# A change to a kernel

A Trainium2 kernel in Tile. Each change is traced through the code before it is run; then its result is given, and at the end why.

## The inputs

From the reference program:

~~~python
D_MODEL = 2048
BATCH = 1
SEQ = 256
DEPTH = 2
N_MIXERS = 2
N_SSD_LAYERS = (DEPTH + 1) // 2
N_DSA_LAYERS = DEPTH // 2
DN_ALPHA = (2.0 * DEPTH) ** 0.25
DN_BETA = (8.0 * DEPTH) ** -0.25
LN_EPS = 1e-5
RMS_EPS = 1e-6
SSD_EXPAND = 2
SSD_D_INNER = SSD_EXPAND * D_MODEL
SSD_HEAD_DIM = 64
SSD_N_HEADS = SSD_D_INNER // SSD_HEAD_DIM
SSD_N_GROUPS = 8
SSD_HEADS_PER_GROUP = SSD_N_HEADS // SSD_N_GROUPS
SSD_D_STATE = 128
SSD_D_CONV = 4
SSD_CHUNK = 256
SSD_CONV_DIM = SSD_D_INNER + 2 * SSD_N_GROUPS * SSD_D_STATE
SSD_IN_DIM = SSD_D_INNER + SSD_CONV_DIM + SSD_N_HEADS
SSD_NORM_GROUP = SSD_D_INNER // SSD_N_GROUPS
DSA_N_HEADS = 32
DSA_HEAD_DIM = 128
DSA_WIDTH = DSA_N_HEADS * DSA_HEAD_DIM
DSA_Q_RANK = 512
DSA_KV_RANK = 256
IDX_N_HEADS = 16
IDX_HEAD_DIM = 64
IDX_TOPK = 256
Q_BLOCK = 128
DSA_IN_DIM = DSA_Q_RANK + DSA_KV_RANK + IDX_HEAD_DIM + IDX_N_HEADS + DSA_WIDTH
kernel_name = 'hybrid_ssd_dsa_deepnorm'
~~~

The reference program's inputs, by name, type and shape:

~~~text
x: float32 [1, 256, 2048]
ssd_w_in: float32 [1, 2048, 10304]
ssd_conv_w: float32 [1, 4, 6144]
ssd_conv_b: float32 [1, 6144]
ssd_dt_bias: float32 [1, 64]
ssd_a_log: float32 [1, 64]
ssd_d_skip: float32 [1, 64]
ssd_norm_g: float32 [1, 4096]
ssd_w_out: float32 [1, 4096, 2048]
dsa_w_in: float32 [1, 2048, 4944]
dsa_q_norm_g: float32 [1, 512]
dsa_kv_norm_g: float32 [1, 256]
dsa_w_uq: float32 [1, 512, 4096]
dsa_w_uk: float32 [1, 32, 256, 128]
dsa_w_uv: float32 [1, 32, 256, 128]
dsa_w_idx_q: float32 [1, 512, 1024]
dsa_w_out: float32 [1, 4096, 2048]
ln_g: float32 [2, 2048]
ln_b: float32 [2, 2048]
~~~

## The kernel

This version passes the check below. Parts that the changes do not touch are left out, as marked.

~~~python
import math
from contextlib import ExitStack
import concourse.bass as bass
import concourse.tile as tile
from concourse import mybir
from concourse.masks import make_identity
from concourse._compat import with_exitstack
F32 = mybir.dt.float32
F32R = mybir.dt.float32r
I32 = mybir.dt.int32
AF = mybir.ActivationFunctionType
ALU = mybir.AluOpType
PSUM = bass.MemoryType.PSUM
P = 128
T = 256
D = 2048
KT = D // P
NG = 8
NH1 = 64
NH2 = 32
NIX = 16
ALPHA = 4.0 ** 0.25
LN_EPS = 1e-5
RMS_EPS = 1e-6
ATT_SCALE = 128.0 ** -0.5
BIG = 1.5e38
GONE = -3.4e38
MAGIC = 1597463007.0
S2 = 0.375 ** 0.2
S1 = -(S2 / 2) ** (1 / 3)
MAGIC1 = MAGIC + math.log2(-S1) * 2.0 ** 23 - 2.0 ** 31
PC_CONV = 0
PC_NORM = 240
PC_SKIP = 272
PC_LNG = 304
PC_LNB = 320
PC_QG = 336
PC_KVG = 340
PC_N = 342
RAW = 4
SPLIT = 4
DT_AT = 4
ON_ACT = 1
EARLY = 8
HELD = 6
LAST = 8
AHEAD = 2
MOVING, STILL, KEYS, TWO = range(4)
class Unit:
    def __init__(self, src, width, pe, use):
        self.src, self.width, self.pe, self.use = src, width, pe, use
class Stream:
    def __init__(self, nc, wraw, whi, wlo):
        self.nc, self.wraw, self.whi, self.wlo = nc, wraw, whi, wlo
        self.units, self.starts, self.active, self.behind = [], {}, [], []
        self.raws, self.parts, self.halfway = {}, {}, {}
        self.pos = self.ready = 0
        self.limit = 1 << 30
        self.homes = {}
        self.wide = 0
        self.extra = {}
    def add(self, src, width, pe, use):
        self.units.append(Unit(src, width, pe, use))
        return len(self.units) - 1
    def side(self, i, gen, behind=False):
        self.starts.setdefault(i, []).append((behind, gen))
    def load(self, i):
        if i < len(self.units):
            u = self.units[i]
            r = self.wraw.tile([P, 1024], F32, tag="raw", name=f"raw{i}")
            dst = r[:, :u.width]
            if len(u.src.shape) == 3:
                dst = dst.rearrange("p (b c) -> p b c", b=u.src.shape[1])
            self.nc.sync.dma_start(dst, u.src)
            self.raws[i] = r
    def convert_halves(self, i):
        r = self.raws.pop(i)
        h, l = self.parts[i] = self.places(i)
        for k in range(2):
            c = slice(k * 512, (k + 1) * 512)
            self.nc.scalar.activation(h[:, c], r[:, c], AF.Copy)
            self.nc.vector.tensor_sub(l[:, c], r[:, c], h[:, c].bitcast(F32))
        self.ready += 1
    def convert(self, i, eng, later=False):
        if i < len(self.units):
            u = self.units[i]
            r = self.raws.pop(i)
            h, l = self.places(i)
            r = r[:, :u.width]
            if u.use in (KEYS, TWO):
                r = r.rearrange("p (a b) -> p a b", a=2)
            self.nc.scalar.activation(h, r, AF.Copy)
            self.halfway[i] = l, r, h.bitcast(F32)
            self.parts[i] = (h, l)
        if not later:
            self.finish(i, eng)
    def places(self, i):
        u = self.units[i]
        if i in self.homes:
            pool, o = self.homes[i]
            t = [pool.tile([P, 1088], F32R, tag=k, name=f"{k}{i}") for k in ("hi", "lo")]
        else:
            o = 16 if u.use == STILL else 0
            t = [pool.tile([P, 1088], F32R, tag=k, name=f"{k}{i}")
                 for pool, k in ((self.whi, "hi"), (self.wlo, "lo"))]
        if u.use == KEYS:
            return [a[:, 32:1056].rearrange("p (a b) -> p a b", a=2) for a in t]
        if u.use == TWO:
            return [a[:, o + 16:o + 720].rearrange("p (a b) -> p a b", a=2)[:, :, 0:336] for a in t]
        return [a[:, o:o + u.width] for a in t]
    def finish(self, i, eng):
        if i in self.halfway:
            eng.tensor_sub(*self.halfway.pop(i))
        self.load(i + RAW)
    def start(self, i):
        assert i == self.ready
        self.convert(i, None, later=True)
        self.ready += 1
    def convert_to(self, end, eng=None):
        while self.ready < min(end, self.limit):
            self.convert(self.ready, eng or self.nc.vector)
            self.ready += 1
    def run(self, end):
        while self.pos < end:
            i = self.pos
            self.convert_to(i + SPLIT)
            self.wide = self.extra.get(i, self.wide)
            self.units[i].pe(*self.parts.pop(i))
            for behind, (fn, *a) in self.starts.pop(i, []):
                (self.behind if behind else self.active).append(fn(*a))
            self.active = [g for g in self.active if next(g, self) is not self]
            self.behind = [g for g in self.behind if next(g, self) is not self]
            self.pos += 1
    def drain(self):
        for g in self.active + self.behind:
            for _ in g:
                pass
        self.active, self.behind = [], []
@with_exitstack
def trunk_kernel(ctx: ExitStack, tc: tile.TileContext, x, xt, w1, wdt, dtp, prm, wo1,
                 wkv, wcq, wix, wg, wab, wo2, lnr, out):
    nc = tc.nc
    ctx.enter_context(tc.manual_schedule())
    cpool = ctx.enter_context(tc.tile_pool(name="cpool", bufs=1))
    big = ctx.enter_context(tc.tile_pool(name="big", bufs=1))
    wraw = ctx.enter_context(tc.tile_pool(name="wraw", bufs=RAW))
    whi = ctx.enter_context(tc.tile_pool(name="whi", bufs=SPLIT))
    wlo = ctx.enter_context(tc.tile_pool(name="wlo", bufs=SPLIT))
    dram = ctx.enter_context(tc.tile_pool(name="dram", bufs=1, space=bass.MemoryType.DRAM))
    p_acc = ctx.enter_context(tc.tile_pool(name="p_acc", bufs=3, space=PSUM))
    p_y = ctx.enter_context(tc.tile_pool(name="p_y", bufs=2, space=PSUM))
    p_m = ctx.enter_context(tc.tile_pool(name="p_m", bufs=2, space=PSUM))
    p_s = ctx.enter_context(tc.tile_pool(name="p_s", bufs=1, space=PSUM))
    st = Stream(nc, wraw, whi, wlo)
    v = nc.vector
    def acc_tile(name):
        return p_acc.tile([P, 512], F32, tag="acc", name=name)
    def y_tile(name):
        return p_y.tile([P, 512], F32, tag="y", name=name)
    def m_tile(name):
        return p_m.tile([P, 512], F32, tag="m", name=name)
    def s_tile(name):
        return p_s.tile([P, 512], F32, tag="s", name=name)
    xT = big.tile([P, KT, 2 * T], F32R, tag="A", name="xT")
    scr = big.tile([P, 8192], F32, tag="C", name="scr")
    xr = scr[:, 0:4096].rearrange("p (k t) -> p k t", k=KT)
    w_dt = scr[:, 4096:5120].rearrange("p (k c) -> p k c", k=KT)
    par = cpool.tile([P, PC_N], F32, tag="par", name="par")
    convh = par[:, PC_CONV:PC_CONV + 240]
    dtb = cpool.tile([P, 2], F32, tag="dtb", name="dtb")
    ident = cpool.tile([P, P], F32, tag="ident", name="ident")
    make_identity(nc, ident)
    cmask = cpool.tile([P, 384], F32, tag="cmask", name="cmask")
    nc.gpsimd.memset(cmask, 1.0)
    for a, w in ((0, 256), (256, 128)):
        nc.gpsimd.affine_select(out=cmask[:, a:a + w], in_=cmask[:, a:a + w], pattern=[[1, w]],
                                compare_op=ALU.is_ge, fill=0.0, base=0, channel_multiplier=-1)
    yg = [big.tile([P, KT, 2 * T], F32R, tag="B", name="yg0"), None]
    def rsqrt(pool, dst, val, n, w, tag):
        t = pool.tile([n, w], F32, tag=tag, name=tag)
        v.tensor_scalar(dst.bitcast(I32), val.bitcast(I32), -0.5, MAGIC, op0=ALU.mult,
                        op1=ALU.add)
        for k in range(3):
            v.tensor_mul(t, dst, dst)
            v.scalar_tensor_tensor(t, t, -0.5, val, op0=ALU.mult, op1=ALU.mult)
            v.scalar_tensor_tensor(dst, t, 1.5, dst, op0=ALU.add, op1=ALU.mult)
    def rsqrt1_steps(dst, val, t):
        v.tensor_scalar(dst.bitcast(I32), val.bitcast(I32), -0.5, MAGIC1, op0=ALU.mult,
                        op1=ALU.add)
        yield
        v.tensor_scalar(t, dst, dst, val, op0=ALU.mult, op1=ALU.mult)
# ... lines 192 to 199 left out
    def now(gen):
        for _ in gen:
            pass
    ssd = ExitStack()
    sp1 = ssd.enter_context(tc.tile_pool(name="sp1", bufs=1))
    sp2 = ssd.enter_context(tc.tile_pool(name="sp2", bufs=2))
    sp3 = ssd.enter_context(tc.tile_pool(name="sp3", bufs=3))
    selr = sp1.tile([P, 2, P], F32R, tag="selr", name="selr")
    sel = selr.bitcast(F32)
    nc.gpsimd.tensor_scalar(selr, ident.unsqueeze(1).broadcast_to([P, 2, P]), 0.0, 0.0,
                            op0=ALU.mult, op1=ALU.add)
    for k in range(2):
        nc.gpsimd.tensor_scalar(selr[:, k, k:k + 1], ident[:, 0:1], 0.0, 1.0 / 512.0,
                                op0=ALU.mult, op1=ALU.add)
    acs_d = dram.tile([NH1, T], F32, tag="acs_d", name="acs_d")
    dtk = sp1.tile([P, 2, NH1], F32, tag="dtk", name="dtk")
    ask = sp1.tile([P, 2, NH1], F32, tag="ask", name="ask")
    p_dt = y_tile("p_dt")
    def small(k, n=P):
        return scr[:, 5120 + P * k:5120 + P * k + n]
    def dt_steps():
# ... lines 221 to 246 left out
        v.tensor_tensor_scan(acs, da, da, 0.0, ALU.add, ALU.bypass)
        nc.gpsimd.dma_start(acs_d, acs)
        yield
        yield
        st.wide = 16
        pt = m_tile("p_dtt")
        nc.tensor.transpose(pt[:, 0:P], dtT, ident)
        for h in range(2):
            o = P + h * NH1
            nc.tensor.transpose(pt[:, o:o + NH1], acs[:, h * P:(h + 1) * P],
                                ident[0:NH1, 0:NH1])
        yield
        v.tensor_copy(dtk.rearrange("p a b -> p (a b)"), pt[:, 0:128])
        v.tensor_copy(ask.rearrange("p a b -> p (a b)"), pt[:, 128:256])
        yield
        yg[1] = big.tile([P, KT, 2 * T], F32R, tag="C", name="yg1")
# ... lines 263 to 281 left out
    def times_x(cell, ks, w, c, kt, first=False, last=False):
        for j, k in enumerate(ks):
            n, st.wide = T + st.wide, 0
            nc.tensor.matmul(cell["ps"][:, 0:n], w[:, k * P:(k + 1) * P],
                             xcell[0][:, kt + j, c * T:c * T + n], start=first and j == 0,
                             stop=last and j == len(ks) - 1, skip_group_check=True)
    def stream_both(q):
        def pe(h, l):
            for b, cell in enumerate(two):
                if q == 0:
                    cell["ps"] = acc_tile(f"acc_two{b}")
                ks = range(4 * b, 4 * b + 4)
                times_x(cell, ks, h, 0, 4 * q, first=q == 0)
                times_x(cell, ks, h, 1, 4 * q)
                times_x(cell, ks, l, 0, 4 * q)
        return pe
# ... lines 298 to 315 left out
    G = [dict() for _ in range(NG)]
    MS = {}
    def conv_steps(g, kind, ci, cc, cell):
        ps = cell["ps"][:, 0:T]
        acc = sp3.tile([P, T], F32, tag="cacc", name=f"ca{cc}")
        def w(k):
            return convh[:, cc * 5 + k:cc * 5 + k + 1]
        nc.scalar.activation(acc, ps, AF.Identity, scale=w(3), bias=w(4))
# ... lines 324 to 329 left out
        if kind == "x":
            dst = sp2.tile([P, T], F32, tag="xs", name=f"xs{g}_{ci}", bufs=12)
        else:
            dst = sp1.tile([P, T], F32, tag=kind, name=f"{kind}{g}")
        nc.scalar.activation(dst, acc, AF.Tanh)
        yield
        v.scalar_tensor_tensor(dst, dst, 1.0, acc, op0=ALU.add, op1=ALU.mult)
        G[g][(kind, ci)] = dst
        yield
    def z_steps(g, ci, cell):
        ps = cell["ps"][:, 0:T]
        zs = sp2.tile([P, T], F32, tag="zs", name=f"zs{g}_{ci}", bufs=4)
        nc.scalar.activation(zs, ps, AF.Tanh, scale=0.5)
        yield
        v.scalar_tensor_tensor(zs, zs, 1.0, ps, op0=ALU.add, op1=ALU.mult)
        G[g][("z", ci)] = zs
        yield
    def cb_steps(g):
        pm = m_tile(f"cb{g}")
        b, c = G[g][("B", 0)], G[g][("C", 0)]
        nc.tensor.matmul(pm[:, 0:256], b[:, 0:P], c, start=True, stop=True)
        nc.tensor.matmul(pm[:, 256:384], b[:, P:T], c[:, P:T], start=True, stop=True)
        yield
        cm = sp2.tile([P, 384], F32, tag="cbm", name=f"cbm{g}")
        v.tensor_mul(cm, pm[:, 0:384], cmask)
        G[g]["cbm"] = cm
        yield
    def abc_steps(g, c):
        h = g * 8 + 2 * c
        a = sp3.tile([P, 2, T], F32, tag="abc", name=f"abc{h}")
        nc.gpsimd.dma_start(a, acs_d[h:h + 2, :].rearrange("(o h) t -> o h t", o=1)
                            .broadcast_to([P, 2, T]))
        G[g][("abc", c)] = a
        yield
    def m_steps(g, c):
        a = G[g].pop(("abc", c))
        es = []
        for k in range(2):
            hh = g * 8 + 2 * c + k
            e = sp3.tile([P, 384], F32, tag="E", name=f"E{hh}")
# ... lines 370 to 382 left out
        for k, e in enumerate(es):
            hh = g * 8 + 2 * c + k
            m = sp2.tile([P, 384], F32, tag="M", name=f"M{hh}", bufs=4)
# ... lines 386 to 389 left out
    def xst_steps(g, half):
        xsT = sp2.tile([P, 2, 2, P], F32, tag="xsT", name=f"xsT{g}_{half}")
        st.wide = 96 if g == half == 0 else 0
        pm = m_tile(f"pxs{g}_{half}")
        for c in (0, 1):
            for s in (0, 1):
                o = (2 * s + c) * P
                nc.tensor.transpose(pm[:, o:o + P],
                                    G[g][("x", 2 * half + c)][:, s * P:(s + 1) * P], ident)
        yield
        h0 = g * 8 + 4 * half
# ... lines 401 to 405 left out
    def y_steps(g, half):
        st.wide = 96
        py = y_tile(f"y{g}_{half}")
        xsT = G[g][("xsT", half)]
        ms = [G[g].pop(("M", 2 * half + c)) for c in (0, 1)]
        for c in (0, 1):
            for s in (0, 1):
# ... lines 413 to 420 left out
        for c, vt in enumerate(vts):
            j = PC_SKIP + g * 4 + 2 * half + c
            v.scalar_tensor_tensor(vt, vt, par[:, j:j + 1], py[:, c * T:(c + 1) * T],
                                   op0=ALU.mult, op1=ALU.add)
            v.tensor_mul(vt, vt, G[g].pop(("z", 2 * half + c)))
        yield
        sqs = [sp2.tile([P, T], F32, tag="sq", name=f"sq{g}_{2 * half + c}", bufs=3)
# ... lines 428 to 431 left out
        if half == 0:
            nc.gpsimd.tensor_add(sqs[1], sqs[1], sqs[0])
            G[g]["sq"] = sqs[1]
            return
        for sq in sqs:
            nc.gpsimd.tensor_add(sq, sq, G[g].pop("sq"))
            G[g]["sq"] = sq
        yield
        if g < NG - 2:
            two = [sp1.tile([P, T], F32R, tag=f"sq{t}", name=f"sq{t}{g}") for t in "hl"]
            nc.scalar.activation(two[0], sq, AF.Copy)
            nc.gpsimd.tensor_sub(two[1], sq, two[0].bitcast(F32))
        yield
        b, k = divmod(g, 2)
# ... lines 446 to 455 left out
    def norm_steps(b):
        ms = sp1.tile([2, T], F32, tag="ms", name=f"msv{b}")
        nc.scalar.activation(ms, MS[b][0:2, 0:T], AF.Copy)
        md, rd = (dram.tile([2, T], F32, tag=t, name=f"{t}{b}") for t in ("ms_d", "rs_d"))
        nc.gpsimd.dma_start(md, ms)
        col = sp1.tile([P, 4], F32, tag="col", name=f"col{b}")
        rcl = sp1.tile([P, 4], F32, tag="rcl", name=f"rcl{b}")
        nc.gpsimd.dma_start(col, md.rearrange("g (q j) -> (g q) j", j=4))
        yield
        yield
        yield
        v.tensor_scalar_add(col, col, 4.0 * RMS_EPS)
        rsqrt(sp1, rcl, col, P, 4, "rq")
        nc.gpsimd.dma_start(rd.rearrange("g (q j) -> (g q) j", j=4), rcl)
        rb = sp1.tile([P, 2, T], F32, tag="rb", name=f"rbs{b}")
        nc.gpsimd.dma_start(rb, rd.rearrange("(o g) t -> o g t", o=1).broadcast_to([P, 2, T]))
        yield
        yield
        yield
        fts = {}
        for c in range(10):
            if c > 1:
                cc = 8 * b + c - 2
                dst = yg[cc // 16][:, cc % 16, :]
                v.tensor_sub(dst[:, T:2 * T], fts.pop(c - 2), dst[:, 0:T].bitcast(F32))
            if 0 < c < 9:
                cc = 8 * b + c - 1
                nc.scalar.activation(yg[cc // 16][:, cc % 16, 0:T], fts[c - 1], AF.Copy)
            if c < 8:
                g, cc = 2 * b + c // 4, 8 * b + c
                ft = fts[c] = sp3.tile([P, T], F32, tag="yf", name=f"yf{cc}")
                v.scalar_tensor_tensor(ft, G[g].pop(("x", c % 4)),
                                       par[:, PC_NORM + cc:PC_NORM + cc + 1],
                                       rb[:, c // 4, :], op0=ALU.mult, op1=ALU.mult)
            yield
# ... lines 491 to 518 left out
        def mm(n, kb, h, l, half, part=None, cols=(0, 512), first=0):
            c0, c1 = cols
            ps = cells[n]["ps"][half][:, c0:c1] if part is None else part
            for k in range(2):
                kk = kb * 2 + k
                a = act[kk // 16][:, kk % 16, :]
                ah = a[:, half * P:(half + 1) * P]
                al = a[:, T + half * P:T + (half + 1) * P]
                hs, ls = h[:, k * 512 + c0:k * 512 + c1], l[:, k * 512 + c0:k * 512 + c1]
                nc.tensor.matmul(ps, ah, hs, start=(kk == 2 * first), stop=False)
                nc.tensor.matmul(ps, ah, ls, start=False, stop=False)
                nc.tensor.matmul(ps, al, hs, start=False, stop=(kk == 31))
        held = []
        def unit(n, kb):
            def pe(h, l):
                if kb == 0:
                    mk = (acc_tile, y_tile)[n % 2]
                    cells[n]["ps"] = [mk(f"{name}{n}_{j}") for j in range(2)]
                mm(n, kb, h, l, 0)
                if n == 3 and kb >= 16 - hold:
                    held.append((n, kb, h, l))
                    if kb == 15:
                        tail(cells[n], held, mm)
                else:
                    mm(n, kb, h, l, 1)
# ... lines 544 to 556 left out
    L = {}
    def residual(n, half, cell):
        cs = slice(n * 512, (n + 1) * 512)
        rr = L["r"][:, half, cs]
        v.scalar_tensor_tensor(rr, L["x"][:, half, cs], ALPHA, cell["ps"][half],
                               op0=ALU.mult, op1=ALU.add)
        for k in range(2):
            v.bn_stats(L["st"][:, half, 2 * n + k, :], rr[:, k * T:(k + 1) * T])
        yield
# ... lines 566 to 585 left out
    def load_x(a, b):
        nc.sync.dma_start(xr[:, a:b, :], xt[:, a:b, :])
    def split_x(a, b):
        nc.scalar.activation(xT[:, a:b, 0:T], xr[:, a:b, :], AF.Copy)
        v.tensor_sub(xT[:, a:b, T:2 * T], xr[:, a:b, :], xT[:, a:b, 0:T].bitcast(F32))
    def times_dt(a, b):
        for kt in range(a, b):
            for h in range(2):
                nc.tensor.matmul(p_dt[h * NH1:(h + 1) * NH1, 0:P], w_dt[:, kt, :],
                                 xr[:, kt, h * P:(h + 1) * P], start=(kt == 0),
                                 stop=(kt == KT - 1), skip_group_check=True)
# ... lines 597 to 599 left out
    def zeros(n):
        for _ in range(n):
            nc.tensor.matmul(p_y0[:, 0:256], zero[:, 0:P], zero[:, 0:256], start=True, stop=True)
    p_y0 = y_tile("zeros")
    zeros(6)
    for i in range(4):
        load_x(4 * i, 4 * i + 4)
        if i < 3:
            st.load(i)
    nc.sync.dma_start(w_dt, wdt)
    st.load(3)
    nc.sync.dma_start(par, prm)
    for h in (0, NH1):
        nc.sync.dma_start(dtb[h:h + NH1, :], dtp)
    split_x(0, 2)
    split_x(2, 4)
# ... lines 616 to 633 left out
    d1 = ctx.enter_context(tc.tile_pool(name="d1", bufs=1))
    between = ExitStack()
    wmore = between.enter_context(tc.tile_pool(name="wmore", bufs=6))
    for i in (-2, -1, 0, 1, 2, 3, 8, 9):
        st.homes[n_o1 + i] = wmore, 56
    rx = big.tile([P, 4, D], F32, tag="A", name="rx")
    L["r"], L["x"] = rx[:, 0:2, :], rx[:, 2:4, :]
    x1f = [rx[:, 2 + k, 0:512].rearrange("p (j t) -> p j t", j=4) for k in range(2)]
    L["st"] = d1.tile([P, 2, 8, 6], F32, tag="st", name="st1")
    for n in range(2):
        cs = slice(n * 1024, (n + 1) * 1024)
        nc.gpsimd.dma_start(L["x"][:, :, cs], x[:, cs].rearrange("(h p) c -> p h c", p=P))
    x1_d = dram.tile([P, 2, D], F32, tag="x1_d", name="x1_d")
    def ln_stats(half):
        mv, rs, ve, t = (d1.tile([P, k], F32, tag=f"{t}{half}", name=f"{t}{half}")
                         for t, k in (("mv", 2), ("rs", 1), ("ve", 1), ("t", 1)))
        v.bn_aggr(mv, L["st"][:, half].rearrange("p a b -> p (a b)"))
        v.tensor_scalar_add(ve, mv[:, 1:2], LN_EPS)
        return mv, rs, rsqrt1_steps(rs, ve, t)
    X1 = []
    def stream_tok(kb, width, cell, name, held=None):
        def mm(kb, h, l, half):
            ps = cell["ps"][half][:, 0:width]
            for k in range(2):
                kt = kb * 2 + k
                ah = X1[0][:, kt, half * P:(half + 1) * P]
                al = X1[0][:, kt, T + half * P:T + (half + 1) * P]
                hs, ls = (w[:, k * 512:(k + 1) * 512] if width == 512 else w[:, k, :]
                          for w in (h, l))
                nc.tensor.matmul(ps, ah, hs, start=(kt == 0), stop=False)
                nc.tensor.matmul(ps, ah, ls, start=False, stop=False)
                nc.tensor.matmul(ps, al, hs, start=False, stop=(kt == 15))
# ... lines 666 to 680 left out
    GT = {}
    def gate_steps(h, cell):
        ps, d2 = cell["ps"][:, 0:T], L["d2"]
        if h < 16:
            g = A["gates"][h]
        else:
            g = d2.tile([P, T], F32, tag="gate", name=f"gate{h}", bufs=7)
        nc.scalar.activation(g, ps, AF.Tanh, scale=0.5)
        yield
        v.scalar_tensor_tensor(g, g, 1.0, ps, op0=ALU.add, op1=ALU.mult)
        GT[h] = g
        yield
    def add_gate(h):
        cell = {"x": xcell}
        for half in range(2):
            i = st.add(wg[h * 2 + half], 1024, stream_w(half, cell, f"g{h}"), STILL)
        st.side(i, (gate_steps, h, cell))
    A = {}
    def lat_norm(cell, width, g0, nt, name, dst):
        bs = d1.tile([P, 2, 6], F32, tag=name + "b", name=name + "b")
        mv = d1.tile([P, 2, 2], F32, tag=name + "m", name=name + "m")
        ss = d1.tile([P, 2], F32, tag=name + "s", name=name + "s")
        rs = d1.tile([P, 2], F32, tag=name + "r", name=name + "r")
# ... lines 704 to 717 left out
        for q in range(nt // 2):
            st.wide = 64
            pm = m_tile(f"{name}t{q}")
            for k in range(2):
                for half in range(2):
                    o = k * T + half * P
                    c = (2 * q + k) * P
                    nc.tensor.transpose(pm[:, o:o + P], tok[:, half, c:c + P], ident)
            yield
            for k in range(2):
                kt = 2 * q + k
                gs = par[:, g0 + kt:g0 + kt + 1]
                hi, lo = A[dst][:, kt, 0:T], A[dst][:, kt, T:2 * T]
                nc.scalar.activation(hi, pm[:, k * T:(k + 1) * T], AF.Copy, scale=gs)
                v.scalar_tensor_tensor(lo, pm[:, k * T:(k + 1) * T], gs, hi.bitcast(F32),
                                       op0=ALU.mult, op1=ALU.subtract)
            yield
    def kidx_steps(cell):
        yield
        tok, kd = A["kv"], A["kd"]
        v.tensor_scalar_mul(A["wi"], tok[:, :, 320:336], 0.25 * 0.125)
        for k in range(2):
            v.tensor_copy(kd[:, :, k * 64:(k + 1) * 64], tok[:, :, 256:320])
        yield
        yield
        st.wide = 64
        pm = m_tile("kdt")
        for half in range(2):
            nc.tensor.transpose(pm[:, half * P:(half + 1) * P], kd[:, half, :], ident)
        yield
        v.tensor_copy(A["kp"], pm[:, 0:T])
        yield
    cells = {"kv": {}, "q": {}}
    held = []
    for kb in range(8):
        i = st.add(wcq[kb], 1024, stream_tok(kb, 512, cells["q"], "qp",
                                             held if kb < EARLY else None), MOVING)
    st.side(i, (lat_norm, cells["q"], 512, PC_QG, 4, "q", "cqT"))
    for kb in range(8):
        i = st.add(wkv[kb], 672, stream_tok(kb, 336, cells["kv"], "kvp"), TWO)
    st.side(i, (lat_norm, cells["kv"], 256, PC_KVG, 2, "kv", "ckvT"))
    st.side(i, (kidx_steps, cells["kv"]))
    gates = iter(range(NH2))
    st.extra[len(st.units) + 1] = 96
    for _ in range(3):
        add_gate(next(gates))
    def idx_pe(q, cell):
        def pe(h, l):
            cell["ps"] = acc_tile(f"ix{q}")
            for k in range(2):
                ps = cell["ps"][:, k * T:(k + 1) * T]
                for kt in range(4):
                    o = (k * 4 + kt) * P
                    nc.tensor.matmul(ps, h[:, o:o + P], cqT[:, kt, 0:T], start=(kt == 0), stop=False)
                    nc.tensor.matmul(ps, h[:, o:o + P], cqT[:, kt, T:2 * T], start=False, stop=False)
                    nc.tensor.matmul(ps, l[:, o:o + P], cqT[:, kt, 0:T], start=False, stop=(kt == 3))
        return pe
    def idx_steps(q, cell):
        qx = A["qx"][:, q]
        nc.scalar.activation(qx.rearrange("p a b -> p (a b)"), cell["ps"], AF.Copy)
        yield
        yield
        kp = A["kp"]
        wi = A["wi"]
        sc = A["sc"]
        for k in range(2):
            c = 2 * q + k
            pj = y_tile(f"sa{c}"), m_tile(f"sb{c}")
            for a, w, b, n in ((P, T, 0, T), (0, P, T, P)):
                for j in range(2):
                    js = slice(64 * j, 64 * j + 64)
                    nc.tensor.matmul(pj[j][:, b:b + n], qx[js, k, a:w], kp[js, 0:n],
                                     start=True, stop=True, skip_group_check=True)
            yield
            for j in range(2):
                r = A["ra"][:, k, j * 384:(j + 1) * 384]
                nc.scalar.activation(r, pj[j][:, 0:384], AF.Relu)
            for j in range(2):
                r = A["ra"][:, k, j * 384:(j + 1) * 384]
                hd = 2 * c + j
                for a, b, n, h in ((128, 0, 256, 1), (0, 256, 128, 0)):
                    v.scalar_tensor_tensor(sc[:, a:a + n], r[:, b:b + n], wi[:, h, hd:hd + 1],
                                           sc[:, a:a + n], op0=ALU.mult, op1=ALU.add)
        yield
    def top_steps():
        sc = A["sc"]
        for k in range(8):
            for j, (a, b) in enumerate(((0, 128), (128, 384))):
                m8 = d2.tile([P, 8], F32, tag=f"m8{j}", name=f"m8_{k}_{j}")
                v.max(m8, sc[:, a:b])
                v.match_replace(sc[:, a:b], m8, sc[:, a:b], GONE)
            yield
        v.tensor_scalar(mb, sc, -3.2e38, -BIG, op0=ALU.is_gt, op1=ALU.mult)
        v.tensor_add(mb, mb, A["cb"])
        yield
    for q in range(4):
        cell = {}
        i = st.add(wix[q], 1024, idx_pe(q, cell), STILL)
        st.side(i, (idx_steps, q, cell))
    st.side(i + 5, (top_steps,), behind=True)
    for _ in range(5):
        add_gate(next(gates))
    PR = {}
    def pair_a(p):
        def pe(h, l):
            pk, pv = acc_tile(f"k{p}"), acc_tile(f"v{p}")
            for k in range(2):
                ps = pk[:, k * T:(k + 1) * T]
                for ct in range(2):
                    o = ct * 256 + k * P
                    nc.tensor.matmul(ps, h[:, 0, o:o + P], ckvT[:, ct, 0:T], start=(ct == 0), stop=False)
                    nc.tensor.matmul(ps, h[:, 0, o:o + P], ckvT[:, ct, T:2 * T], start=False, stop=False)
                    nc.tensor.matmul(ps, l[:, 0, o:o + P], ckvT[:, ct, 0:T], start=False, stop=(ct == 1))
            for s in range(2):
                ps = pv[:, s * T:(s + 1) * T]
                for ct in range(2):
                    o = ct * 256
                    ch = ckvT[:, ct, s * P:(s + 1) * P]
                    cl = ckvT[:, ct, T + s * P:T + (s + 1) * P]
                    nc.tensor.matmul(ps, ch, h[:, 1, o:o + T], start=(ct == 0), stop=False)
                    nc.tensor.matmul(ps, ch, l[:, 1, o:o + T], start=False, stop=False)
                    nc.tensor.matmul(ps, cl, h[:, 1, o:o + T], start=False, stop=(ct == 1))
            PR[p] = {"pk": pk, "pv": pv}
        return pe
    def pair_b(p):
        def pe(h, l):
            pq = s_tile(f"q{p}")
            for k in range(2):
                ps = pq[:, k * T:(k + 1) * T]
                for kt in range(4):
                    o = (k * 4 + kt) * P
                    nc.tensor.matmul(ps, h[:, o:o + P], cqT[:, kt, 0:T], start=(kt == 0), stop=False)
                    nc.tensor.matmul(ps, h[:, o:o + P], cqT[:, kt, T:2 * T], start=False, stop=False)
                    nc.tensor.matmul(ps, l[:, o:o + P], cqT[:, kt, 0:T], start=False, stop=(kt == 3))
            PR[p]["pq"] = pq
        return pe
    def evac_steps(p, names):
        for nm in names:
            ps = PR[p]["p" + nm]
            if nm == "v":
                hi, lo = (d2.tile([P, T], F32R, tag=f"hv{k}", name=f"hv{p}_{k}", bufs=3)
                          for k in range(2))
                t = d2.tile([P, T], F32, tag="hv2", name=f"hv{p}_2", bufs=3)
                nc.scalar.activation(hi, ps[:, 0:T], AF.Copy)
                nc.scalar.activation(t, ps[:, T:2 * T], AF.Copy)
                v.tensor_sub(lo, ps[:, 0:T], hi.bitcast(F32))
                PR[p]["v"] = hi, lo, t
                continue
            pp = ps.rearrange("p (k t) -> p k t", k=2)
            w = T if nm == "k" else P
            if nm == "q" and p == 0:
                d2.tile([P, 16], F32, tag="gap2", name="gap2", bufs=1)
            hi, lo = (d2.tile([P, 2, w], F32R, tag=f"h{nm}{k}", name=f"h{nm}{p}_{k}") for k in range(2))
            t = d2.tile([P, 2, P], F32, tag=f"h{nm}2", name=f"h{nm}{p}_2")
            nc.scalar.activation(hi, pp[:, :, T - w:T], AF.Copy)
            v.tensor_sub(lo, pp[:, :, T - w:T], hi.bitcast(F32))
            nc.scalar.activation(t, pp[:, :, 0:P], AF.Copy)
            PR[p][nm] = hi, lo, t
        yield
    def head_steps(h):
        p, k = divmod(h, 2)
        (qh, ql, q1), (kh, kl, k1) = ([a[:, k, :] for a in PR[p][nm]] for nm in "qk")
        vh, vl, v2 = (a[:, k * P:(k + 1) * P] for a in PR[p]["v"])
        pl = y_tile(f"lg{h}")
        nc.tensor.matmul(pl[:, 128:384], qh, kh, start=True, stop=False)
        nc.tensor.matmul(pl[:, 128:384], qh, kl, start=False, stop=False)
        nc.tensor.matmul(pl[:, 128:384], ql, kh, start=False, stop=True)
        nc.tensor.matmul(pl[:, 0:128], q1, k1, start=True, stop=True)
        yield
        lg = d2.tile([P, 384], F32, tag="lg", name=f"lgs{h}")
        mx = d2.tile([P, 2], F32, tag="mx", name=f"mx{h}")
        sm = d2.tile([P, 2], F32, tag="sm", name=f"sm{h}")
        rn = d2.tile([P, 2], F32, tag="rn", name=f"rn{h}")
        parts = ((0, 0, 128), (1, 128, 384))
        for j, a, b in parts:
            v.tensor_tensor_reduce(out=lg[:, a:b], in0=pl[:, a:b], in1=mb[:, a:b],
                                   scale=-ATT_SCALE, scalar=3.0e38, op0=ALU.add, op1=ALU.min,
                                   accum_out=mx[:, j:j + 1])
        yield
        for j, a, b in parts:
            nc.scalar.activation(lg[:, a:b], lg[:, a:b], AF.Exp, scale=-1.0,
                                 bias=mx[:, j:j + 1], accum_out=sm[:, j:j + 1])
        yield
        v.reciprocal(rn, sm)
        for j, a, b in parts:
            v.tensor_scalar(lg[:, a:b], lg[:, a:b], rn[:, j:j + 1], 0.5,
                            op0=ALU.mult, op1=ALU.mult)
        yield
        yield
        pt = m_tile(f"pt{h}")
        for a in (0, 128, 256):
            nc.tensor.transpose(pt[:, a:a + 128], lg[:, a:a + 128], ident)
        yield
        if h == 0:
            d2.tile([P, 48], F32, tag="gap3", name="gap3", bufs=1)
        ph, pl = (d2.tile([P, T], F32R, tag=f"prT{j}", name=f"prT{h}_{j}") for j in range(2))
        p2 = d2.tile([P, P], F32, tag="prT2", name=f"prT{h}_2")
        nc.scalar.activation(ph, pt[:, 0:T], AF.Copy)
        nc.scalar.activation(p2, pt[:, T:384], AF.Copy)
        v.tensor_sub(pl, pt[:, 0:T], ph.bitcast(F32))
        yield
        yield
        po = y_tile(f"o{h}")
        nc.tensor.matmul(po[:, 0:T], vh, ph, start=True, stop=False)
        nc.tensor.matmul(po[:, 0:T], vh, pl, start=False, stop=False)
        nc.tensor.matmul(po[:, 0:T], vl, ph, start=False, stop=False)
        nc.tensor.matmul(po[:, P:T], v2, p2, start=False, stop=True)
        yield
        og = d2.tile([P, T], F32, tag="og", name=f"og{h}")
        v.tensor_mul(og, po[:, 0:T], GT.pop(h))
        if h == 0:
            OG.append(big.tile([P, KT, 2 * T], F32R, tag="A", name="og0"))
        if h == 16:
            OG.append(big.tile([P, KT, 2 * T], F32R, tag="C", name="og1"))
        dst = OG[h // 16][:, h % 16, :]
        yield
        nc.scalar.activation(dst[:, 0:T], og, AF.Copy)
        yield
        v.tensor_sub(dst[:, T:2 * T], og, dst[:, 0:T].bitcast(F32))
        yield
    OG = []
    left = NH2 - 8
    for p in range(NH2 // 2):
        src = wab[2 * p]
        i = st.add(wab[2 * p], 1024, pair_a(p), KEYS)
        st.side(i, (evac_steps, p, ("k", "v")))
        i = st.add(wab[2 * p + 1], 1024, pair_b(p), STILL)
        st.side(i, (evac_steps, p, ("q",)))
        if p == 0:
            st.extra[i + 1] = 64
        st.side(i + 3, (head_steps, 2 * p))
        st.side(i + 5, (head_steps, 2 * p + 1))
        n = (left * (p + 1)) // 16 - (left * p) // 16
        for _ in range(n):
            add_gate(next(gates))
    n_heads = len(st.units)
    def residual2(n, half, cell):
        cs = slice(n * 512, (n + 1) * 512)
        rr = L["r"][:, half, cs]
        v.scalar_tensor_tensor(rr, rr, ALPHA, cell["ps"][half], op0=ALU.mult, op1=ALU.add)
        for k in range(2):
            v.bn_stats(L["st"][:, half, 2 * n + k, :], rr[:, k * T:(k + 1) * T])
        yield
    out_proj(wo2, OG, "o2_", residual2, 13, lambda *a: L["tail2"](*a), LAST)
    pts = {}
    def normed(half, between=()):
        mv, rs, steps = ln_stats(half)
        for step in between:
            next(step, None)
            next(steps, None)
        now(steps)
        for step in between:
            now(step)
        nm = d1.tile([P, 1], F32, tag=f"nm{half}", name=f"nm{half}")
        on_act = ((2,), (1, 3))[half]
        for n in range(4):
            if n == on_act[0]:
                v.scalar_tensor_tensor(nm, mv[:, 0:1], -1.0, rs, op0=ALU.mult, op1=ALU.mult)
            s = L["r"][:, half, n * 512:(n + 1) * 512]
            if n in on_act:
                nc.scalar.activation(s, s, AF.Identity, scale=rs, bias=nm)
            else:
                v.tensor_scalar(s, s, mv[:, 0:1], rs, op0=ALU.subtract, op1=ALU.mult)
    def turn(half, q):
        pts[half, q] = pm = (m_tile, m_tile, s_tile, y_tile)[q](f"x1t{half}{q}")
        for j in range(4):
            kt = 4 * q + j
            nc.tensor.transpose(pm[:, j * P:(j + 1) * P], L["r"][:, half, kt * P:(kt + 1) * P],
                                ident)
    def put(half, q):
        t = x1f[q % 2]
        for j in range(4):
            kt = 4 * q + j
            gs, bs = (par[:, c + kt:c + kt + 1] for c in (PC_LNG, PC_LNB))
            nc.scalar.activation(t[:, j, :], pts[half, q][:, j * P:(j + 1) * P], AF.Identity,
                                 scale=gs, bias=bs)
        hi, lo = (X1[0][:, 4 * q:4 * q + 4, o + half * P:o + (half + 1) * P] for o in (0, T))
        if q < 2:
            v.tensor_copy(hi, t)
        else:
            nc.scalar.activation(hi, t, AF.Copy)
        yield
        v.tensor_sub(lo, t, hi.bitcast(F32))
    def tail1(cell, held, mm):
        st.start(n_o1 + 2)
        st.start(n_o1 + 3)
        now(residual(3, 0, cell))
        normed(0)
        X1.append(big.tile([P, KT, 2 * T], F32R, tag="B", name="x1T"))
        xcell[0] = X1[0]
        for a in held[:4]:
            mm(*a, 1)
        turn(0, 0)
        turn(0, 1)
        mm(*held[4], 1)
        turn(0, 2)
        turn(0, 3)
        mm(*held[5], 1)
        st.limit = n_o1 + EARLY
        st.finish(n_o1 + 2, v)
        st.finish(n_o1 + 3, v)
        now(put(0, 0))
        now(put(0, 1))
        st.convert_to(n_o1 + 5)
        now(residual(3, 1, cell))
        st.convert_to(n_o1 + 6)
        p2, p3 = put(0, 2), put(0, 3)
        def split():
            st.start(n_o1 + 6)
            st.start(n_o1 + 7)
            yield
            st.finish(n_o1 + 6, v)
        normed(1, (p2, p2, p3, p3, split()))
        st.finish(n_o1 + 7, v)
    def early(kb):
        if kb == 6:
            turn(1, 0)
            turn(1, 1)
            now(put(1, 0))
            now(put(1, 1))
        elif kb == 7:
            turn(1, 2)
            turn(1, 3)
            now(put(1, 2))
            now(put(1, 3))
            st.limit = n_o1 + EARLY + 2
            st.convert_to(st.limit)
    L.update(tail1=tail1, early=early)
    st.run(n_o1)
    st.drain()
    sC = big.tile([P, 8192], F32, tag="C", name="sC")
    o = [0]
    def area(*shape):
        n = math.prod(shape)
        t = sC[:, o[0]:o[0] + n]
        o[0] += n
        if len(shape) == 2:
            t = t.rearrange("p (a b) -> p a b", a=shape[0])
        elif len(shape) == 3:
            t = t.rearrange("p (a b c) -> p a b c", a=shape[0], b=shape[1])
        return t
    A.update(kv=area(2, 336), q=area(2, 512), wi=area(2, NIX), kd=area(2, P),
             kp=area(T), qx=area(4, 2, T), ra=area(2, 768), sc=area(384),
             cb=area(384))
    free = area(6, T)
    A["gates"] = ([free[:, k, :] for k in range(6)] + [A["qx"][:, k // 2, k % 2, :] for k in range(8)]
                  + [A["q"][:, 0, k * T:(k + 1) * T] for k in range(2)])
    nc.gpsimd.memset(A["cb"], 0.0)
    for a, w, b in ((0, 128, 0), (128, 256, 128)):
        nc.gpsimd.affine_select(out=A["cb"][:, a:a + w], in_=A["cb"][:, a:a + w],
                                pattern=[[-1, w]], compare_op=ALU.is_ge, fill=-BIG, base=b,
                                channel_multiplier=1)
    nc.gpsimd.tensor_copy(A["sc"], A["cb"])
    st.run(n_o1 + EARLY)
    nc.gpsimd.dma_start(x1_d, L["r"])
    st.run(n_o1 + EARLY + 2)
    between.close()
    lat = ctx.enter_context(tc.tile_pool(name="lat", bufs=1))
    lat.tile([P, 56], F32, tag="gap0", name="gap0")
    cqT = lat.tile([P, 4, 2 * T], F32R, tag="cqT", name="cqT")
    lat.tile([P, 16], F32, tag="gap1", name="gap1")
    ckvT = lat.tile([P, 2, 2 * T], F32R, tag="ckvT", name="ckvT")
    A.update(ckvT=ckvT, cqT=cqT)
    mb = lat.tile([P, 384], F32, tag="mb", name="mb")
    heads = ExitStack()
    d2 = L["d2"] = heads.enter_context(tc.tile_pool(name="d2", bufs=2))
    def x1_steps():
        for n in range(4):
            cs = slice(n * 512, (n + 1) * 512)
            gb = [d2.tile([P, 512], F32, tag=t, name=f"gb{n}_{t}") for t in ("hk0", "hk1")]
            for k in range(2):
                nc.gpsimd.dma_start(gb[k], lnr[k:k + 1, cs].broadcast_to([P, 512]))
            yield
            for op, w in ((v.tensor_mul, gb[0]), (v.tensor_add, gb[1])):
                for half in range(2):
                    r = L["r"][:, half, cs]
                    yield
                    op(r, r, w)
    def last(cell, held, mm):
        r, sts = L["r"], L["st"]
        def mean(half):
            mv, rs, ve, t = (d1.tile([P, k], F32, tag=f"{a}{half}", name=f"{a}{half}")
                             for a, k in (("mv", 2), ("rs", 1), ("ve", 1), ("t", 1)))
            v.bn_aggr(mv, sts[:, half].rearrange("p a b -> p (a b)"))
            v.tensor_scalar_add(ve, mv[:, 1:2], LN_EPS)
            return mv, rs, rsqrt1_steps(rs, ve, t)
        def cut(half, n):
            cs = slice(n * 512, (n + 1) * 512)
            return r[:, half, cs], gbf[:, 0, cs], gbf[:, 1, cs]
        def center(half, n, mv):
            s, g, _ = cut(half, n)
            v.scalar_tensor_tensor(s, s, mv[:, 0:1], g, op0=ALU.subtract, op1=ALU.mult)
        def scale(half, n, rs):
            s, _, b = cut(half, n)
            v.scalar_tensor_tensor(s, s, rs, b, op0=ALU.mult, op1=ALU.add)
            cs = slice(n * 512, (n + 1) * 512)
            nc.sync.dma_start(out[half * P:(half + 1) * P, cs], s)
        def normed2(half):
            mv, rs, steps = mean(half)
            for n in range(4):
                next(steps, None)
                next(steps, None)
                center(half, n, mv)
            now(steps)
            for n in range(4):
                scale(half, n, rs)
        def normed2b():
            mv, rs, steps = mean(1)
            neg = cmask[:, P:2 * P]
            nc.scalar.activation(neg, nident, AF.Copy, scale=mv[:, 0:1])
            for n in range(3):
                for t in turned[n]:
                    nc.tensor.matmul(sums[n], turned[3], t, start=t is turned[n][0], stop=False)
            for t in c3a:
                nc.tensor.matmul(sums[3][:, 0:T], turned[3], t, start=t is c3a[0], stop=False,
                                 skip_group_check=True)
            nc.tensor.matmul(sums[3][:, T:2 * T], ident, c3b, start=False, stop=False,
                             skip_group_check=True)
            for n in range(4):
# ... lines 1137 to 1139 left out
            for n in range(4):
                s, _, b = cut(1, n)
                v.scalar_tensor_tensor(s, sums[n], rs, b, op0=ALU.mult, op1=ALU.add)
                nc.sync.dma_start(out[P:2 * P, n * 512:(n + 1) * 512], s)
        part = m_tile("part")
        k = len(held) - 4
        for a in held[:k]:
# ... lines 1147 to 1153 left out
        normed2(0)
        nident = cmask[:, 0:P]
        nc.scalar.activation(nident, ident, AF.Copy, scale=-1.0)
        v.scalar_tensor_tensor(c3, c3, ALPHA, cell["ps"][1], op0=ALU.mult, op1=ALU.add)
        v.bn_stats(sts[:, 1, 6, :], c3[:, 0:256])
        g3 = cut(1, 3)[1]
        c3a = [wturn.tile([P, T], F32R, tag=f"c3a{k}", name=f"c3a{k}") for k in "hl"]
# ... lines 1161 to 1165 left out
        c3b = wturn.tile([P, T], F32, tag="c3b", name="c3b")
        nc.gpsimd.tensor_mul(c3b, c3[:, 256:512], g3[:, 256:512])
        v.bn_stats(sts[:, 1, 7, :], c3[:, 256:512])
        normed2b()
    L["tail2"] = last
    st.run(n_heads)
    fin = big.tile([P, 4, D], F32, tag="B", name="fin")
    L["r"], gbf = fin[:, 0:2, :], fin[:, 2:4, :]
    nc.gpsimd.dma_start(fin[:, 0:2, :], x1_d)
    st.side(n_heads + 7, (x1_steps,))
    nc.gpsimd.dma_start(gbf, lnr[2:4, :].rearrange("(o h) t -> o h t", o=1).broadcast_to([P, 2, D]))
    st.run(n_heads + 40)
    heads.close()
    wmore = ctx.enter_context(tc.tile_pool(name="wlast", bufs=4))
    for i in range(len(st.units) - 4, len(st.units)):
        st.homes[i] = wmore, 0
    wturn = ctx.enter_context(tc.tile_pool(name="wturn", bufs=1))
    turned = [[cqT[:, n, :], (cqT[:, 3, :], ckvT[:, 0, :], ckvT[:, 1, :])[n]]
              for n in range(3)] + [wturn.tile([P, P], F32R, tag="idr", name="idr")]
    def turned_steps():
        nc.scalar.activation(turned[3], ident, AF.Copy)
        for n in range(3):
            s, g = L["r"][:, 1, n * 512:(n + 1) * 512], gbf[:, 0, n * 512:(n + 1) * 512]
            v.tensor_mul(s, s, g)
            yield
            nc.scalar.activation(turned[n][0], s, AF.Copy)
            yield
            v.tensor_sub(turned[n][1], s, turned[n][0].bitcast(F32))
            yield
    st.side(len(st.units) - 14, (turned_steps,))
# ... lines 1196 to 1199 left out
    def blocks(w, cols):
        k, n = w.shape
        w = w.reshape(k // 256, 2, P, n // cols, cols).transpose(3, 0, 2, 1, 4)
        return w.reshape(-1, P, 2 * cols)
    def columns(w):
        n = w.shape[1]
        return w.reshape(2, 8, P, n // P, P).transpose(3, 0, 2, 1, 4).reshape(-1, P, 1024)
    def chan(a):
        a = a.reshape((-1, P) + a.shape[1:])
        return np.swapaxes(a, 0, 1).reshape(P, -1)
# ... lines 1210 to 1222 left out
    def pairs(w, nk):
        return w.reshape(nk, P, 16, 256).transpose(2, 1, 0, 3)
# ... lines 1225 to 1244 left out
def kernel(**inputs):
    import numpy as _np
    import concourse.bacc as _bacc
    import concourse.tile as _tile
    from concourse import mybir as _mybir
    from concourse.bass_utils import run_bass_kernel_spmd as _run
    nc = _bacc.Bacc("TRN2", target_bir_lowering=False, num_devices=1)
    arrays, args = {}, []
    for name, a in _arrays({k: _np.asarray(a) for k, a in inputs.items()}).items():
        a = _np.ascontiguousarray(a)
        arrays[f"in_{name}_dram"] = a
        args.append(nc.dram_tensor(f"in_{name}_dram", a.shape, _mybir.dt.from_np(a.dtype), kind="ExternalInput").ap())
    args.append(nc.dram_tensor("out_0_dram", (T, D), _mybir.dt.float32, kind="ExternalOutput").ap())
# ... lines 1258 to 1262 left out
~~~

## The check

Each version is built for the chip and then run in the instruction-level simulator with its race detector on. The run must end, and the outputs must be finite and agree with the reference within bounds. A version can fail by a data race, a semaphore race, a deadlock, NaN or inf, wrong values, a read of memory that it has not written, or a refusal by the build. The simulator fills memory that was never written with NaN and refuses most reads of bytes that still belong to an earlier tile. Tile gives a tile its slot at its first write; tiles of one tag take their slots in the order in which the code first writes them, while other ready work may be reordered; a deadlock over slots is found when the kernel is built.

## Change 1, to the kernel above

~~~diff
--- before.py
+++ after.py
@@ -8,6 +8,7 @@
 F32 = mybir.dt.float32
 F32R = mybir.dt.float32r
 I32 = mybir.dt.int32
+U16 = mybir.dt.uint16
 AF = mybir.ActivationFunctionType
 ALU = mybir.AluOpType
 PSUM = bass.MemoryType.PSUM
@@ -902,16 +903,21 @@
         for j, a, b in parts:
             v.tensor_scalar(lg[:, a:b], lg[:, a:b], rn[:, j:j + 1], 0.5,
                             op0=ALU.mult, op1=ALU.mult)
-        yield
-        yield
-        pt = m_tile(f"pt{h}")
-        for a in (0, 128, 256):
-            nc.tensor.transpose(pt[:, a:a + 128], lg[:, a:a + 128], ident)
+        halves = cmask.bitcast(U16)
+        turned = d2.tile([P, 768], U16, tag="ptu", name=f"ptu{h}", bufs=1)
+        nc.gpsimd.tensor_copy(halves.rearrange("p (a t) -> p a t", a=2),
+                              lg.bitcast(U16).rearrange("p (t a) -> p a t", a=2))
+        nc.sync.dma_start_transpose(turned.rearrange("p (k t) -> p k t", k=6), halves)
+        yield
+        yield
+        pt = d2.tile([P, 384], F32, tag="ptf", name=f"ptf{h}", bufs=1)
+        nc.gpsimd.tensor_copy(pt.bitcast(U16).rearrange("p (t a) -> p a t", a=2),
+                              turned.rearrange("p (a t) -> p a t", a=2))
         yield
         if h == 0:
             d2.tile([P, 48], F32, tag="gap3", name="gap3", bufs=1)
         ph, pl = (d2.tile([P, T], F32R, tag=f"prT{j}", name=f"prT{h}_{j}") for j in range(2))
-        p2 = d2.tile([P, P], F32, tag="prT2", name=f"prT{h}_2")
+        p2 = par[:, P * k:P * (k + 1)]
         nc.scalar.activation(ph, pt[:, 0:T], AF.Copy)
         nc.scalar.activation(p2, pt[:, T:384], AF.Copy)
         v.tensor_sub(pl, pt[:, 0:T], ph.bitcast(F32))
@@ -923,7 +929,7 @@
         nc.tensor.matmul(po[:, 0:T], vl, ph, start=False, stop=False)
         nc.tensor.matmul(po[:, P:T], v2, p2, start=False, stop=True)
         yield
-        og = d2.tile([P, T], F32, tag="og", name=f"og{h}")
+        og = d2.tile([P, T], F32, tag="og", name=f"og{h}", bufs=1)
         v.tensor_mul(og, po[:, 0:T], GT.pop(h))
         if h == 0:
             OG.append(big.tile([P, KT, 2 * T], F32R, tag="A", name="og0"))
~~~

### Trace

Step 1. Hunks in order.
- Hunk 1 adds the name `U16 = mybir.dt.uint16`.
- Hunk 2 in `head_steps` drops the PSUM tile `pt{h}` (tag "m") and three PE transposes. It adds a GpSimd copy of `lg` into `cmask` as two u16 planes, an SP transposing DMA into `turned` (tag "ptu", bufs=1, 1536 B), and a GpSimd copy into `pt` (tag "ptf", bufs=1, 1536 B, SBUF). `p2` moves from tag "prT2" to `par[:, P*k:P*(k+1)]`.
- Hunk 3 sets tag "og" to bufs=1.

Step 2. Index arithmetic of the new transpose. `lg.bitcast(U16)` is 768 wide, with element 2t+a being half a of column t. `"p (t a) -> p a t"` into `"p (a t) -> p a t"` puts half a of column t at a*384+t. Both sides have shape [128,2,384].
The DMA takes a [128,768] source to [128,6,128]. Read as out[p,k,t] = in[t,128k+p], block k = 3a+j holds half a of the transpose of `lg[:, 128j:128j+128]`, so `turned[p, a*384+128j+t]` is half a of lg[t,128j+p].
The last copy joins halves a=0,1 at 2*(128j+t)+a, so pt[p,128j+t] = lg[t,128j+p]. The old code gave the same for a in (0,128,256). Block 0: columns 0..127; middle block 4 (a=1, j=1): high halves of 128..255; block 5: high halves of 256..383. The planes close onto the same values.

Step 3. Do u16 copies on GpSimd alter bits? The ordinary elementwise path computes in fp32, and integers up to 65535 are below 2^24, so source and destination of the same u16 type are exact. The operands are `cmask`, `lg`, `turned` and `pt`, all in SBUF, so the rule against PSUM on GpSimd is kept. No NaN pattern can arise, since the halves are carried as integers.

Step 4. Is the DMA legal? The Trainium skill's DMA page requires an HWDGE issuer, an SBUF destination, a 2-byte dtype, a partition count in multiples of 16 and 32-byte alignment. `nc.sync` is HWDGE, `turned` is SBUF, 128 partitions, u16 is 2 bytes, block offsets are 256 B. The page's list names bf16 and fp16; whether the builder takes uint16 and a 3-D destination under `dma_start_transpose` is not shown by the printed lines. It stays the main residual risk, along with the block order assumed in step 2.

Step 5. Two transposing streams corrupt each other by the same page. Every transposing DMA in the printed code is the one in `head_steps`, on SP. The rest are plain `dma_start`. One stream only.

Step 6. Does bufs=1 on "ptu" deadlock? Count resumptions of one head: 1 logits, 2 reduce, 3 exp, 4 scale plus copy plus DMA, 5 empty, 6 copy into `pt`, 7 `ph`/`p2`/`pl`, 8 empty, 9 `po` matmuls, 10 `og`, 11 hi, 12 lo. The yield count is the same as before.
Heads start at `i + 3` and `i + 5`. With left=24, n is 1 for p=0, so the next pair_b is at i+4 and head 2 starts at i+7; for p=1, n=2, pair_b is 6 later and the next starts 4 after head 3. The least gap is 2 units.
When head h+1 is at resumption 4, head h is at 6 or later; `self.active` keeps older generators first, so head h's read of `turned` is written before head h+1's write. Heads 0/1, 15/16 and 30/31 have gaps of at least 2 also. The slot is released by an earlier instruction, so no cycle.

Step 7. "ptf": written at 6, last read at 7. Head h+1 reaches 6 when head h has passed 7. "og": written at 10, last read by the `tensor_sub` at 12. Head h+1 reaches 10 as head h runs 12, and head h, being earlier in the list, goes first. Gap 2 is exactly enough, by list order.

Step 8. Is `cmask` free? `cb_steps` reads it in the SSD part, drained before `st.run(n_o1 + EARLY)`. `last` writes `nident = cmask[:, 0:P]` and `neg` itself before use, after the heads. Between heads, the next copy into `cmask` comes after the prior DMA in program order and shares the tile, so Tile orders it by a write-after-read wait. All 384 columns are rewritten each time. Left-out lines 1137 to 1139 of `normed2b` are unseen.

Step 9. Is `par[:, 0:256]` free? It holds conv parameters (0..239) and norm columns 240..255. Their printed readers are `conv_steps` and `norm_steps`, SSD work completed by `st.drain()`. Later readers use PC_LNG 304, PC_LNB 320, PC_QG 336 and PC_KVG 340, all above 255. k is `divmod(h, 2)[1]` and no loop in the generator's own scope rebinds it, so the slices are 0..127 and 128..255. Head h+2 writes the same half at its 7, when head h is at least 4 further on, past the matmul at 9. The dtype stays F32 against `v2`, also F32.

Step 10. Space, in bytes per partition, during d2. big 98304, wraw 16384, whi and wlo 34816, cpool about 3456, lat 14112, d1 about 1088 (partly left out). Subtotal 168160.
d2 before: gate 7168, m8 128, hv 9216, gap2 64, hk 8192+2048, hq 4096+2048, lg 3072, mx/sm/rn 192, gap3 192, prT0/1 4096, prT2 1024, og 2048: 43584. Total 211744.
After: minus 1024 minus 1024 plus 3072 gives 212768. The usable size by the Trainium skill's SBUF page is about 208 KiB, 212992. It fits, subject to the unseen `lat_norm` lines. This is narrow, and the og and prT2 economies are what make it fit.

Step 11. Queue neighbours. On SP the transpose waits for the GpSimd copy, and later weight loads queue behind it. The copy depends on `lg`, whose producers are all earlier in the code, so the wait cannot loop back to a later load. On GpSimd the neighbours are plain DMAs such as `gbf`, whose waits are on earlier work. The second copy waits for the DMA's completion through Tile. On PE the removed transposes take their waits with them; "m" tiles simply rotate less.

Step 12. Local name `turned` in `head_steps` shadows the outer `turned` only inside that generator; `last` and `turned_steps` use the outer one. `heads.close()` follows `st.run(n_heads + 40)`, well after head 31's twelfth resumption.

Step 13. No printed line yields a fault. The riskiest access is the transposing DMA from `halves` into `turned`; its ordering closes through the shared tiles, and its layout closes by step 2. What remains is a builder refusal: the narrow space, or uint16 in the transpose. The forecast is a pass.

Verdict before the run: it passes the check (chance of passing: 73 in 100).

### Result

The version passed the check.

## Why change 1 passed

A near version deadlocked:

~~~text
DeadlockException: Deadlock detected!
Tile gate23_11831 (needed by I-11832, InstActivation from kernel.py::689) is waiting for a slot of tag 'gate' of pool 'd2' (bufs=7); all of that tag's slots are held by gate16_10646, gate17_10842, gate18_11047, gate19_11140, gate20_11336, gate21_11541, gate22_11634.
Tile raw321_11837 (needed by I-11838, InstDMACopy from kernel.py::75) is waiting for a slot of tag 'raw' of pool 'wraw' (bufs=4); all of that tag's slots are held by raw317_11640, raw318_11699, raw319_11751, raw320_11795.
[cut]
~~~

From that version to this one:

~~~diff
--- before.py
+++ after.py
@@ -918,5 +918,5 @@
             d2.tile([P, 48], F32, tag="gap3", name="gap3", bufs=1)
         ph, pl = (d2.tile([P, T], F32R, tag=f"prT{j}", name=f"prT{h}_{j}") for j in range(2))
-        p2 = d2.tile([P, P], F32, tag="prT2", name=f"prT{h}_2")
+        p2 = par[:, P * k:P * (k + 1)]
         nc.scalar.activation(ph, pt[:, 0:T], AF.Copy)
         nc.scalar.activation(p2, pt[:, T:384], AF.Copy)
@@ -930,6 +930,6 @@
         nc.tensor.matmul(po[:, P:T], v2, p2, start=False, stop=True)
         yield
-        og = GT.pop(h)
-        v.tensor_mul(og, po[:, 0:T], og)
+        og = d2.tile([P, T], F32, tag="og", name=f"og{h}", bufs=1)
+        v.tensor_mul(og, po[:, 0:T], GT.pop(h))
         if h == 0:
             OG.append(big.tile([P, KT, 2 * T], F32R, tag="A", name="og0"))
~~~

The easiest place to break is the life of a gate tile. `tag="gate", ... bufs=7` serves heads 16 and up, so gate23 reuses the slot of gate16.

Count units from the first pair. Pair 8 begins at 40, so head 16 starts at 44. Its tenth resumption, `v.tensor_mul(og, po[:, 0:T], GT.pop(h))`, falls at unit 53. Pair 10 begins at 50, so gate23's two weight units are 52 and 53, and its first `nc.scalar.activation(g, ps, AF.Tanh, scale=0.5)` is also at 53. Head 16 is older in `self.active`, so its multiply comes first, as the last reader of gate16. Only list order puts the multiply before it in the code.

The near version wrote `og = GT.pop(h)`, so gate16 stayed in use until head 16's `v.tensor_sub(dst[:, T:2 * T], og, ...)`, its twelfth resumption, at unit 55. Gate23 at 53 then needs a slot that only a later instruction frees. The message names gate23 waiting on gate16 to gate22; the full raw slots are likely a consequence.

The separate `og` with bufs=1 ends the gate's life at 10. Its 1024 bytes are paid for by moving `p2` from "prT2" (2 x 512) into `par`. Tile's slot rule, from the task's text, and the code decide the case.

The trace in hindsight. The forecast was right. Steps 6 and 7 come nearest: they set out the twelve resumptions and show that "og" with one buffer is just enough, by list order. The trace never asked about tag "gate", though the same count gives its margin: head 16's multiply and gate23's first write share unit 53. So its reasons close only part of the real risk.

The result settles step 4's doubts: the builder took uint16 and the three-dimensional destination, and the block order assumed in step 2 gave right values. It also settles that the tiles of step 10 fit, though not that its sum, 212768, is exact; that step leaned on unseen `lat_norm` lines, and steps 8 and 9 on left-out ones. Nothing was run on a chip.

To carry over. When a change makes a result overwrite its input tile, or gives it a tile of its own, find the new last reader of the input and count whether it is written before the first write of the tile that reuses that slot.
